# A change to a kernel

A Trainium2 kernel in Tile for eight cores. Each change is traced through the code before it is run; then its result is given, and at the end why.

## The inputs

From the reference program:

~~~python
D_MODEL = 1024
BATCH = 1
SEQ = 1024
DEPTH = 1
D_MIX = D_MODEL
RWKV_WIDTH = D_MIX // 2
RWKV_HEAD = 64
RWKV_HEADS = RWKV_WIDTH // RWKV_HEAD
GMLP_WIDTH = D_MIX - RWKV_WIDTH
GMLP_GROUPS = 8
GMLP_GROUP_DIM = GMLP_WIDTH // GMLP_GROUPS
CHUNK = 128
DECAY_LORA = 64
AAA_LORA = 64
GATE_LORA = 128
D_FF = 2816
RMS_EPS = 1e-6
GN_EPS = 64e-5
LN_EPS = 1e-5
FFN_RES_SCALE = 0.5
D_SHIFT = 3 * RWKV_WIDTH + DECAY_LORA + AAA_LORA + GATE_LORA
D_IN = D_SHIFT + 2 * GMLP_WIDTH
kernel_name = "hymba_rwkv7_gmlp_macaron"
_first_inputs = setup_float32
_narrow_inputs = setup_float32
~~~

The reference program's inputs, by name, type and shape, before any split over the cores:

~~~text
x: bfloat16 [1, 1024, 1024]
ffn1_norm: bfloat16 [1, 1024]
ffn1_w1: bfloat16 [1, 1024, 2816]
ffn1_w3: bfloat16 [1, 1024, 2816]
ffn1_w2: bfloat16 [1, 2816, 1024]
mix_norm: bfloat16 [1, 1024]
w_in: bfloat16 [1, 1024, 2816]
mu_shift: bfloat16 [1, 1792]
w0: bfloat16 [1, 512]
w_lora_up: bfloat16 [1, 64, 512]
a0: bfloat16 [1, 512]
a_lora_up: bfloat16 [1, 64, 512]
g_lora_up: bfloat16 [1, 128, 512]
k_k: bfloat16 [1, 512]
k_a: bfloat16 [1, 512]
r_k: bfloat16 [1, 8, 64]
gn_w: bfloat16 [1, 512]
gn_b: bfloat16 [1, 512]
sgu_ln_g: bfloat16 [1, 512]
sgu_ln_b: bfloat16 [1, 512]
sgu_w: bfloat16 [1, 8, 128, 128]
sgu_b: bfloat16 [1, 8, 128]
w_out: bfloat16 [1, 1024, 1024]
ffn2_norm: bfloat16 [1, 1024]
ffn2_w1: bfloat16 [1, 1024, 2816]
ffn2_w3: bfloat16 [1, 1024, 2816]
ffn2_w2: bfloat16 [1, 2816, 1024]
final_norm: bfloat16 [1024]
~~~

## The kernel

This version passes the check below. Parts that the changes do not touch are left out, as marked.

~~~python
from concourse import mybir
import concourse.bass as bass
import concourse.tile as tile
from concourse.replica_groups import get_cc_xor_peer_info
BF = mybir.dt.bfloat16
F32 = mybir.dt.float32
U16 = mybir.dt.uint16
ACT = mybir.ActivationFunctionType
ALU = mybir.AluOpType
AX = mybir.AxisListType.X
M8 = ("core_a", "core_b", "hbm")
GROUPS = [list(range(8))]
# ... lines 13 to 33 left out
def bc(ap, n):
    return ap.unsqueeze(1).broadcast_to([ap.shape[0], n, ap.shape[1]])
def bl(ap, n):
    return ap.unsqueeze(2).broadcast_to([ap.shape[0], ap.shape[1], n])
def kernel(tc, ins, outs):
    nc = tc.nc
    V, S, G, T, D = nc.vector, nc.scalar, nc.gpsimd, nc.tensor, nc.sync
    pid = D.partition_id()
    from contextlib import ExitStack
    with ExitStack() as es:
# ... lines 44 to 47 left out
        def bank(dt=F32):
            return pp.tile([128, 512 if dt == F32 else 1024], dt, name="bank", tag="bank")
        SYNC = mybir.DependencyInfo(mybir.DependencyClass.Sync, mybir.DependencyReason.DATA)
        xin = ins["x"][0]
        n1c = cp.tile([128, 8], BF, name="n1c")
        with nc.allow_non_contiguous_dma(reason="small"):
            D.dma_start(out=n1c[:], in_=ins["ffn1_norm"][0].rearrange("(k p) -> p k", p=128))
# ... lines 55 to 58 left out
        def load_ffn(n, after=None):
            class Q:
                def dma_start(self, **k):
                    i = nc.sync.dma_start(**k)
                    if after is not None:
                        tc.add_manual_dep(i.ins, after, SYNC, reason="after the exchanges")
# ... lines 65 to 68 left out
            s1 = ins[f"ffn{n}_w1"][0].rearrange("(k p) f -> p k f", p=128)
            s3 = ins[f"ffn{n}_w3"][0].rearrange("(k p) f -> p k f", p=128)
            cut = (0, 1, 2, 4, 6, 8) if n == 1 else (0, 8)
            for k0, k1 in zip(cut, cut[1:]):
                D.dma_start(out=w1[:, k0:k1, :], in_=s1[:, k0:k1, :])
                D.dma_start(out=w3[:, k0:k1, :], in_=s3[:, k0:k1, :])
# ... lines 75 to 77 left out
            D.dma_start(out=w2[:, 0:2, :], in_=ins[f"ffn{n}_w2"][0][0:256, :].rearrange("(k p) f -> p k f", p=128))
            D.dma_start(out=w2[0:96, 2, :], in_=ins[f"ffn{n}_w2"][0][256:352, :])
# ... lines 80 to 89 left out
        wsrc = ins["w_in"][0].rearrange("(k p) f -> p k f", p=128)
        mixg = cp.tile([128, 1024], BF, name="mixg")
        D.dma_start(out=mixg[:], in_=ins["mix_norm"][0:1, :].broadcast_to([128, 1024]))
        for a in range(0, 8, 2):
            D.dma_start(out=win[:, a:a + 2, :], in_=wsrc[:, a:a + 2, 0:1792])
        wba = wp.tile([128, 8, 672], BF, name="wba")
        hv = cp.tile([128, 10, 64], BF, name="hv")
        W0, A0, KK, KA, RK, GW, GB, MU = 0, 1, 2, 3, 4, 5, 6, 7
        for i, nm in enumerate(("w0", "a0", "k_k", "k_a", "r_k", "gn_w", "gn_b")):
            s = ins[nm][0] if nm == "r_k" else ins[nm]
            D.dma_start(out=hv[:, i, :], in_=s[0:1, :].broadcast_to([128, 64]))
        mus = ins["mu_shift"][0:1, 0:1536].rearrange("o (i h j) -> o i h j", i=3, h=8)
# ... lines 102 to 104 left out
        with nc.allow_non_contiguous_dma(reason="small"):
            D.dma_start(out=mul[:], in_=ins["mu_shift"][0, 1536:1792].rearrange("(k p) -> p k", p=128))
        wup = cp.tile([128, 128], BF, name="wup")
        G.memset(wup[:], 0.0)
        D.dma_start(out=wup[0:64, 0:64], in_=ins["w_lora_up"][0])
        D.dma_start(out=wup[64:128, 64:128], in_=ins["a_lora_up"][0])
        gup = cp.tile([128, 64], BF, name="gup")
        D.dma_start(out=gup[:], in_=ins["g_lora_up"][0])
        D.dma_start(out=wba[:], in_=wsrc[:, :, 1792:2464])
# ... lines 114 to 116 left out
        def late_loads(after):
            for i in (D.dma_start(out=wout[:], in_=ins["w_out"][0].rearrange("(k p) f -> p k f", p=128)),
                      D.dma_start(out=n2g[:], in_=ins["ffn2_norm"][0:1, :].broadcast_to([128, 1024])),
                      D.dma_start(out=fng[:], in_=ins["final_norm"][:].unsqueeze(0).broadcast_to([128, 1024]))):
                tc.add_manual_dep(i.ins, after, SYNC, reason="after the exchanges")
        lng = cp.tile([128, 512], BF, name="lng")
        D.dma_start(out=lng[:], in_=ins["sgu_ln_g"][0:1, :].broadcast_to([128, 512]))
        lnb = cp.tile([128, 512], BF, name="lnb")
        D.dma_start(out=lnb[:], in_=ins["sgu_ln_b"][0:1, :].broadcast_to([128, 512]))
        wsg = ap.tile([128, 8, 128], BF, name="wsg")
        D.dma_start(out=wsg[:], in_=ins["sgu_w"][0].rearrange("g t s -> t g s"))
        sgb8 = cp.tile([8, 128], BF, name="sgb8")
        D.dma_start(out=sgb8[:], in_=ins["sgu_b"][0])
        guph = cp.tile([128, 64], BF, name="guph")
        def sel(t, pat, cm, base, op, fill, src=None):
            G.affine_select(out=t, in_=src if src is not None else t, pattern=pat, compare_op=op, fill=fill, base=base, channel_multiplier=cm)
# ... lines 133 to 135 left out
        epsc = cp.tile([128, 4], F32, name="epsc")
        for i, e in enumerate((1e-6, 1e-5, 64e-5, 0.0)):
            V.memset(epsc[:, i:i + 1], e)
# ... lines 139 to 146 left out
        class Act:
            def _note(self, i):
                if acts["set"] is not None:
                    tc.add_manual_dep(i.ins, acts["set"], NOSYNC, reason="order")
                acts["prev"].append(i.ins.name)
                return i
            def activation(self, *a, **k):
                return self._note(nc.scalar.activation(*a, **k))
            def copy(self, *a, **k):
                return self._note(nc.scalar.copy(*a, **k))
            def mul(self, *a, **k):
                return self._note(nc.scalar.mul(*a, **k))
        S = Act()
        def act_set(name):
            p = nc.scalar.preload_act_table_set(name)
            for q in acts["prev"]:
                tc.add_manual_dep(p.ins, q, NOSYNC, reason="order")
            if not acts["prev"] and acts["set"] is not None:
                tc.add_manual_dep(p.ins, acts["set"], NOSYNC, reason="order")
            acts["prev"], acts["set"] = [], p.ins.name
        LNEXP, SILU, GELU = "natural_log_exp_and_others", "silu_and_others", "gelu_and_others"
        hT = [[ap.tile([128, 512], BF, name=f"hT{f}_{h}", tag=f"hT{f}_{h}") for h in range(2)] for f in range(3)]
        def up_wide(fw, rhs, th, mid=None):
            us = [(bank(), bank()) for _ in FT]
            for k in range(8):
                if mid is not None:
# ... lines 173 to 177 left out
        def up_one(fw, rhs, th, f):
            fo, fn = FT[f]
            u1, u3 = bank(), bank()
# ... lines 181 to 186 left out
        mark = {}
        def ffn_down_rs(w2):
# ... lines 189 to 194 left out
            with tc.collective(replica_groups=GROUPS, shared_outs=recv, sems=3) as cc:
                for q, (co, cw) in enumerate(PIECES):
                    for tt in range(8):
                        ps = bank()
# ... lines 199 to 203 left out
                        else:
                            mark["cast"] = V.tensor_scalar(part[q][:, tt, :], ps[:, 0:cw], 0.5, None, ALU.mult).ins.name
                    inc = cc.remote_dma_broadcast_einops(recv[q], part[q], remote_sem=cc.sems[q], rearrange="R p S f -> S p R f")
                    cc.wait_inc(cc.sems[q], inc, acquire=[recv[q]])
        def rms_scale(ss, n):
            rs = ap.tile([128, n], F32, name="rs", tag=f"rs{n}", bufs=2)
            S.activation(rs[:], ss, ACT.Ln, bias=epsc[:, 0:1])
            S.activation(rs[:], rs[:], ACT.Exp, scale=-0.5)
# ... lines 212 to 215 left out
        def stage1(h, kss):
            for ks in kss:
                bs = {k2: bank(BF) for k2 in ks}
                for i in range(4):
                    for k2 in ks:
                        for kk in range(2):
                            T.transpose(bs[k2][:, kk * 512 + i * 128: kk * 512 + (i + 1) * 128], xr[h * 4 + i][:, (k2 * 2 + kk) * 128:(k2 * 2 + kk + 1) * 128], idn[:])
                for k2 in ks:
                    for kk in range(2):
                        V.tensor_scalar(xT[h][:, k2 * 2 + kk, :], bs[k2][:, kk * 512:(kk + 1) * 512], n1f[:, k2 * 2 + kk:k2 * 2 + kk + 1], None, ALU.mult)
        def stage1_sq(h):
            ss = ap.tile([128, 4], F32, name="ss", tag="ss", bufs=2)
            for i in range(4):
                jk = ap.tile([128, 1024], BF, name="junk", tag="junk", bufs=2)
                S.activation(jk[:], xr[h * 4 + i], ACT.Square, scale=1.0 / 32, accum_out=ss[:, i:i + 1])
            return rms_scale(ss[:], 4)
        def stage1b(h, rs):
# ... lines 233 to 235 left out
            b = bank()
# ... lines 237 to 245 left out
        r1 = lambda k, th: xT[th][:, k, :]
        with tc.manual_schedule(engines={ET.PE, ET.Activation, ET.DVE}):
            act_set(LNEXP)
            wz = bank()
# ... lines 250 to 262 left out
            us = up_wide(f1, r1, 0, mid)
            stage1b(1, s1_)
            pend = list(us)
            for f in range(3):
                gated1(*pend.pop(0))
                pend.append(up_one(f1, r1, 1, f))
            for u in pend:
                gated1(*u)
        wbb = wp.tile([128, 8, 352], BF, name="wbb", tag="w1")
        D.dma_start(out=wbb[:], in_=wsrc[:, :, 2464:2816])
        ffn_down_rs(f1[2])
        act_set(LNEXP)
        def reduce_recv(q, res):
            b = bank()
# ... lines 277 to 281 left out
        def normed(src, pieces, gain, out, keep=None):
            ss = ap.tile([128, len(pieces)], F32, name="ss2", tag=f"ss2{len(pieces)}", bufs=2)
            xg = ap.tile([128, 1024], F32, name="xg", tag="xg")
            for q, (co, cw) in enumerate(pieces):
                jk = ap.tile([128, 1024], BF, name="junk", tag="junk", bufs=2)
                S.activation(jk[:, 0:cw], src[q], ACT.Square, scale=1.0 / 32, accum_out=ss[:, q:q + 1])
                V.tensor_tensor(xg[:, co:co + cw], src[q], gain[:, co:co + cw], ALU.mult)
            s1 = ap.tile([128, 1], F32, name="s1", tag="s1", bufs=2)
            V.tensor_reduce(s1[:], ss[:], AX, ALU.add)
            rs = rms_scale(s1[:], 1)
            if keep is not None:
# ... lines 293 to 295 left out
            S.activation(out[1], xg[:, 512:1024], ACT.Copy, scale=rs[:, 0:1])
            if keep is not None:
                for q, (co, cw) in enumerate(pieces[:-1]):
                    V.tensor_copy(keep[:, co:co + cw], src[q])
        def warm(n):
            b = bank()
            for i in range(n):
                T.matmul(b[:], lhsT=zero[:, 0:128], rhs=zero[:], start=i == 0, stop=i == n - 1)
        x1 = ap.tile([128, 1024], F32, name="x1", tag="x1")
        h2 = ap.tile([128, 1024], BF, name="h2", tag="h2")
        h2T = ap.tile([128, 8, 128], BF, name="h2T")
        def rms_late(get, pieces, gain, h, hT_, keep):
# ... lines 308 to 312 left out
            def gained(q):
# ... lines 314 to 316 left out
                S.activation(jk[:, 0:cw], src[q], ACT.Square, scale=1.0 / 32, accum_out=ss[:, q:q + 1])
            def turned(q):
                co, cw = pieces[q]
                b = bank(BF)
                for k in range(co // 128, (co + cw) // 128):
                    T.transpose(b[:, k * 128 - co:(k + 1) * 128 - co], h[:, k * 128:(k + 1) * 128], idn[:])
                o, i = hT_[:, co // 128:(co + cw) // 128, :], b[:, 0:cw].rearrange("p (k t) -> p k t", t=128)
                V.tensor_copy(o, i) if q == last else S.copy(o, i)
            src = [None] * n
            for q in range(n):
                src[q] = get(q)
                gained(q)
                if q:
                    turned(q - 1)
            turned(last)
            s1 = ap.tile([128, 1], F32, name="s1", tag="s1", bufs=2)
            V.tensor_reduce(s1[:], ss[:], AX, ALU.add)
            rs = rms_scale(s1[:], 1)
            rp = ap.tile([128, 2], BF, name="rp", tag="rp", bufs=2)
            V.tensor_copy(rp[:, 0:1], rs[:])
            V.tensor_tensor(rp[:, 1:2], rs[:], rp[:, 0:1], ALU.subtract)
            def kept():
                for q, (co, cw) in enumerate(pieces):
# ... lines 340 to 354 stand in the diff
        G.memset(onesr[:], 1.0)
        def tri(name, conds, val=1.0):
            t = cp.tile([128, 128], BF, name=name)
            G.memset(t[:], val)
            for cs, ct, b0 in conds:
                sel(t[:], [[ct, 128]], cs, b0, ALU.is_ge, 0.0)
            return t
        c_in = tri("c_in", [(-1, 1, 0)])
        c_ex = tri("c_ex", [(-1, 1, -1)])
        c_gt = tri("c_gt", [(1, -1, -1)])
        half = tri("half", [(-1, 0, 63)])
        l_in = cp.tile([128, 128], BF, name="l_in")
        G.tensor_tensor(l_in[:], c_in[:], half[:], ALU.subtract)
        l_ex = cp.tile([128, 128], BF, name="l_ex")
        G.tensor_tensor(l_ex[:], c_ex[:], half[:], ALU.subtract)
        hones = cp.tile([128, 2], BF, name="hones")
        G.tensor_copy(hones[:, 0:1], half[:, 0:1])
        G.tensor_tensor(hones[:, 1:2], onesr[:, 0:1], half[:, 0:1], ALU.subtract)
        dsh = cp.tile([128, 128], BF, name="dsh")
        G.memset(dsh[:], 0.0)
        sel(dsh[:], [[-1, 128]], 1, 1, ALU.not_equal, 1.0)
        sel(dsh[:], [[-1, 128]], 1, 0, ALU.not_equal, -1.0)
# ... lines 377 to 382 left out
        G.tensor_copy(mk2[:, 1, :], c_in[:])
# ... lines 384 to 393 left out
            m = cp.tile([128, n, b], BF, name=f"levT{b}")
            G.memset(m[:], 1.0)
            sel(m[:], [[-2 * b, n], [0, b]], 1, 0, ALU.is_ge, 0.0)
            sel(m[:], [[2 * b, n], [0, b]], -1, b - 1, ALU.is_ge, 0.0)
            levT[b] = m
        G.tensor_scalar(guph[:], gup[:], 0.5, None, ALU.mult)
        G.tensor_scalar(hv[:, KK, :], hv[:, KK, :], -1.0, None, ALU.mult)
        G.tensor_scalar(hv[:, KA, :], hv[:, KA, :], 0.5, None, ALU.mult)
        aup = cp.tile([128, 2, 64], BF, name="aup")
        dmu = cp.tile([128, 2, 128], BF, name="dmu")
        dmi = cp.tile([128, 2, 128], BF, name="dmi")
        muf = cp.tile([128, 2], F32, name="muf")
        G.tensor_copy(muf[:], mul[:])
        muc = cp.tile([128, 2], F32, name="muc")
        G.tensor_scalar(muc[:], muf[:], -1.0, 1.0, ALU.mult, ALU.add)
        for j in range(2):
            G.tensor_scalar(dmu[:, j, :], idn[:], muf[:, j:j + 1], None, ALU.mult)
            G.tensor_scalar(dmi[:, j, :], idn[:], muc[:, j:j + 1], None, ALU.mult)
        for i, mm_ in enumerate((muc, muf)):
            G.tensor_scalar(aup[64:128, i, :], wup[64:128, 64:128], mm_[64:128, 0:1], None, ALU.mult)
        wsT = cp.tile([128, 8, 128], BF, name="wsT")
        def spatial():
# ... lines 416 to 422 stand in the diff
        def to_T(src, nk, name):
            dst = ap.tile([128, nk, 128], BF, name=name)
            h = nk // 2
            for e in range(2):
                b = bank(BF)
                for k in range(h):
                    T.transpose(b[:, k * 128:(k + 1) * 128], src[:, (e * h + k) * 128:(e * h + k + 1) * 128], idn[:])
                o, i = dst[:, e * h:(e + 1) * h, :], b[:, 0:h * 128].rearrange("p (k t) -> p k t", k=h)
                S.copy(o, i) if e else V.tensor_copy(o, i)
            return dst
        def proj(c0, b=None, k0=0, k1=8, gm=False):
            b = b if b is not None else bank()
            for k in range(k0, k1):
                T.matmul(b[:], lhsT=h2T[:, k, :], rhs=(wba if gm else win)[:, k, c0:c0 + 512], start=k == 0, stop=k == 7)
            return b
        lor = ap.tile([128, 2, 128], BF, name="lor")
        prkv = ap.tile([128, 3, 8, 64], BF, name="prkv")
        rl = [ap.tile([128, 1025], BF, name=f"rl{j}") for j in range(2)]
        for j in range(2):
            G.memset(rl[j][:, 0:1], 0.0)
        rlv = [x[:, 1:1025].rearrange("p (r t) -> p r t", r=8) for x in rl]
        rr = ap.tile([128, 3, 8, 64], BF, name="rr")
        zall = [ap.tile([128, 8, 512], BF, name=f"zall{i}", tag=f"part{i}") for i in range(2)]
        for z in (zall[0][:], zall[1][:, 0:4, :]):
            tc.add_manual_dep(G.memset(z.bitcast(F32), 0.0).ins, mark["cast"], SYNC, reason="after the sends")
        for i in range(4):
            G.tensor_copy(zall[1][:, 4 + i, :].rearrange("p (c t) -> p c t", c=4), bc(idn[:], 4))
# ... lines 450 to 452 left out
        yall = ap.tile([128, 8, 64], BF, name="yall")
# ... lines 454 to 458 left out
        def v4(apx):
            return apx.rearrange("p (c j) -> p c j", c=4)
        def hvb(i):
            return bc(hv[:, i, :], 8)
# ... lines 463 to 468 left out
        R = [St(), St()]
        for g in range(2):
            R[g].g, R[g].c0 = g, 4 * g
        r0, r1 = R
        A = St()
# ... lines 474 to 476 left out
        def proj_ev(i, b, eng):
            if eng:
                S.activation(f3(prkv[:, i]), b[:], ACT.Copy, scale=rs2[:, 0:1])
            else:
                V.tensor_scalar(f3(prkv[:, i]), b[:], rs2[:, 0:1], None, ALU.mult)
        def gate_mm(g):
            R[g].gb = bank()
            T.matmul(R[g].gb[:], lhsT=dmi[:, 1, :], rhs=rl[1][:, 1 + g * 512:1 + (g + 1) * 512], start=True, stop=False)
            T.matmul(R[g].gb[:], lhsT=dmu[:, 1, :], rhs=rl[1][:, g * 512:(g + 1) * 512], start=False, stop=True)
        def gate_th(g):
            R[g].sg = t([128, 512], BF, "sg")
            S.activation(R[g].sg[:], R[g].gb[:], ACT.Tanh, scale=0.5)
        def gate_up():
            A.Lg = bank()
# ... lines 491 to 493 left out
        def gate_out():
            A.gt = t8(BF, "gt")
            S.copy(f3(A.gt[:]), A.Lg[:])
            A.gw = t8(BF, "gw")
            G.tensor_tensor(A.gw[:], A.gt[:], hvb(GW), ALU.mult)
        def decay_lora(g):
            b = bank()
# ... lines 501 to 504 left out
        def rate():
            b = bank()
            T.matmul(b[:], lhsT=onesr[64:65, :], rhs=hv[64:65, A0:A0 + 1, :].broadcast_to([1, 8, 64]), start=True, stop=False)
            for c in range(8):
                for i, o in enumerate((1, 0)):
                    T.matmul(b[:, c * 64:(c + 1) * 64], lhsT=rl[0][64:128, c * 128 + o:c * 128 + o + 128], rhs=aup[64:128, i, :], start=False, stop=c == 7 and i == 1)
            A.tha = ap.tile([128, 8, 64], F32, name="tha", tag="junk", bufs=2)
            S.activation(f3(A.tha[:]), b[:], ACT.Tanh, scale=0.5)
        def decay():
            b = bank()
# ... lines 515 to 518 left out
            S.activation(f3(A.thw[:]), b[:], ACT.Tanh, scale=0.5)
        def sig_w():
            A.sig = ap.tile([128, 8, 64], BF, name="sig", tag="hT2_0")
            V.tensor_scalar(A.sig[:], A.thw[:], 0.5, 0.5, ALU.mult, ALU.add)
        def neg_a():
            A.na = ap.tile([128, 8, 64], BF, name="na", tag="hT2_1")
            V.tensor_scalar(A.na[:], A.tha[:], -0.5, -0.5, ALU.mult, ALU.add)
        A.x = {}
        def shift_pm(i):
            V.tensor_tensor(A.pm[:, i], rr[:, i], hvb(MU + i), ALU.mult)
        def shift(i, eng=1):
            b = bank()
# ... lines 531 to 533 left out
            S.copy(f3(A.rkv[:, i]), b[:]) if eng else V.tensor_copy(f3(A.rkv[:, i]), b[:])
            A.x[i] = A.rkv[:, i]
        def t(shape, dt, name, bufs=2):
            return rw.tile(shape, dt, name=name, tag=name, bufs=bufs)
        def t8(dt, name):
            return t([128, 8, 64], dt, name, 1)
        def key_dir():
            V.tensor_tensor(A.nkk[:], A.x[1], hvb(KK), ALU.mult)
            S.activation(A.sq[:], A.nkk[:], ACT.Square)
        def key_sum():
            V.tensor_reduce(A.ss[:], A.sq[:], AX, ALU.add)
            V.tensor_scalar(A.ss[:], A.ss[:], 1e-24, None, ALU.max)
        def key_rs():
            S.activation(A.ss[:], A.ss[:], ACT.Ln, scale=float(2 ** 20))
            S.activation(A.ss[:], A.ss[:], ACT.Exp, scale=-0.5, bias=lnc[:, 0:1])
        def cums():
            sigf = f3(A.sig[:])
            A.Lr, A.La = bank(), bank()
            T.matmul(A.Lr[:], lhsT=l_in[:], rhs=sigf, start=True, stop=True)
            T.matmul(A.La[:], lhsT=l_ex[:], rhs=sigf, start=True, stop=True)
        def exps():
            ep = ap.tile([128, 4, 8, 64], BF, name="ep", tag="xg")
            A.eR, A.eI, A.eA, A.nkn = (ep[:, i] for i in range(4))
            S.activation(f3(A.eR), A.Lr[:], ACT.Exp, scale=KAPPA)
            S.activation(f3(A.eI), A.Lr[:], ACT.Exp, scale=-KAPPA)
            S.activation(f3(A.eA), A.La[:], ACT.Exp, scale=KAPPA)
        def cums2():
            A.Lc, A.em = bank(), bank()
            T.matmul(A.Lc[:], lhsT=c_gt[:], rhs=f3(A.sig[:]), start=True, stop=True)
            for c in range(8):
                T.matmul(A.em[0:64, c * 2:c * 2 + 2], lhsT=A.sig[:, c, :], rhs=hones[:], start=True, stop=True)
        def exps2():
            A.eC = t8(BF, "eC")
            S.activation(f3(A.eC[:]), A.Lc[:], ACT.Exp, scale=KAPPA)
            S.activation(f3(emd[:]), A.em[0:64, 0:16], ACT.Exp, scale=KAPPA)
        def k2_t1():
            A.t1 = ap.tile([128, 8, 64], F32, name="t1", tag="gv")
            kb = ap.tile([128, 2, 8, 64], BF, name="kb", tag="h2")
            A.k2, A.b_ = kb[:, 0], kb[:, 1]
            V.scalar_tensor_tensor(A.t1[:], A.tha[:], -1.0, hvb(KA), ALU.add, ALU.mult)
        def k2_mul():
            V.scalar_tensor_tensor(A.k2, A.t1[:], 1.0, A.x[1], ALU.add, ALU.mult)
        def a_dir():
            V.tensor_tensor(A.nkn, A.nkk[:], bl(A.ss[:], 64), ALU.mult)
            V.tensor_tensor(A.b_, A.nkn, A.na[:], ALU.mult)
        def tilde():
            A.rt, A.kt, A.bt = t8(BF, "rt"), t8(BF, "kt"), t8(BF, "bt")
            A.rhs = t([128, 2, 8, 64], BF, "rhs", 1)
# ... lines 582 to 588 stand in the diff
            b1, b2 = bank(BF), bank(BF)
            for x, b, o in ((A.bt[:], b2, 0), (A.rhs[:, 0], b1, 0), (A.rt[:], b1, 1), (A.kt[:], b2, 1)):
                for q in range(2):
                    T.transpose(b[:, (q * 2 + o) * 128:(q * 2 + o + 1) * 128], x[:, d.c0 + 2 * q:d.c0 + 2 * q + 2, :], idn[:])
            A.mark = S.copy(d.AR[:].rearrange("p q i t -> p (q i t)"), b1[:, 0:512]).ins.name
            V.tensor_copy(d.BK[:].rearrange("p q i t -> p (q i t)"), b2[:, 0:512])
        def pair_M(d):
            d.MN1 = t([128, 4, 2, 128], BF, "MN1")
            d.MN2 = t([128, 4, 2, 128], BF, "MN2")
            d.Tm, d.TT = tslot[2 * d.g], tslot[2 * d.g + 1]
            MN1e = d.MN1[:].rearrange("p (q e) i t -> p q e i t", e=2)
            for e in range(2):
                m = bank()
                pr = slice(e * 64, e * 64 + 64)
                for q in range(2):
                    T.matmul(m[:, q * 128:(q + 1) * 128], lhsT=d.BK[pr, q, 0, :], rhs=d.AR[pr, q, 0, :], start=True, stop=True)
                m2 = bank()
                for q in range(2):
                    T.matmul(m2[:, q * 128:(q + 1) * 128], lhsT=d.AR[pr, q, 0, :], rhs=d.BK[pr, q, 0, :], start=True, stop=True)
                S.copy(MN1e[:, :, e, 0, :], m[:, 0:256].rearrange("p (c t) -> p c t", c=2))
                V.copy_predicated(left(d.Tm.rearrange("p (q e) t -> p q e t", e=2)[:, :, e, :], 1, 0), lev[1][:].unsqueeze(1).broadcast_to([128, 2, 64, 1]).bitcast(U16),
                                  left(m2[:, 0:256].rearrange("p (c t) -> p c t", c=2), 1, 0))
        def pair_M2(d):
            V.copy_predicated(left(d.TT, 1, 1), m4(levT[1], 1).bitcast(U16), left(d.MN1[:, :, 0, :], 1, 1))
        def pair_N(d, which, i, o, msk):
            out = []
            for e in range(2):
                h = {}
                def mm(e=e, h=h):
                    h["m"] = bank()
# ... lines 619 to 621 left out
                def ev(e=e, h=h):
                    de = getattr(d, which)[:].rearrange("p (q e) i t -> p q e i t", e=2)
                    V.tensor_tensor(de[:, :, e, o, :], h["m"][:, 0:256].rearrange("p (c t) -> p c t", c=2), bc(msk[:], 2), ALU.mult)
                out.append((mm, ev))
            return out
        def u2_in(d):
            b = bank()
            for c in range(4):
                T.matmul(b[:, c * 64:(c + 1) * 64], lhsT=d.MN2[:, c, 0, :], rhs=A.x[2][:, d.c0 + c, :], start=True, stop=True)
            S.copy(A.rhs[:, 1, d.c0:d.c0 + 4], v4(b[:, 0:256]))
        def pool_a():
            A.bp, A.kp = t8(BF, "bp"), t8(BF, "kp")
            G.tensor_tensor(A.kp[:], A.k2, A.eC[:], ALU.mult)
            G.tensor_tensor(A.bp[:], A.b_, A.eC[:], ALU.mult)
            A.rk = t8(F32, "rk")
            G.tensor_tensor(A.rk[:], A.x[0], A.k2, ALU.mult)
            G.tensor_tensor(A.rk[:], A.rk[:], hvb(RK), ALU.mult)
            A.dD = t([64, 8, 64], F32, "dD", 1)
            G.tensor_tensor(A.dD[:], bc(idn[0:64, 0:64], 8), bl(emd[:, :, 1], 64), ALU.mult)
        def bonus():
            bs_ = t([128, 8], F32, "bns", 1)
            V.tensor_reduce(bs_[:], A.rk[:], AX, ALU.add)
            gb = t8(F32, "gb")
            G.tensor_tensor(gb[:], A.x[2], bl(bs_[:], 64), ALU.mult)
            G.tensor_tensor(gb[:], gb[:], hvb(GB), ALU.add)
            A.gbf = gb
        def bonus_gate():
            A.gb = t8(BF, "gbb")
            G.tensor_tensor(A.gb[:], A.gbf[:], A.gt[:], ALU.mult)
        LV = (2, 4, 8, 16, 32, 64)
        def level(li, pe=(), dve=(), act=()):
            b = LV[li]
            dve = list(dve)
            yt, yb, zp = {}, {}, {}
            for d in R:
                zp[d.g] = bank()
                for c in range(4):
                    T.matmul(zp[d.g][:, c * 64:(c + 1) * 64], lhsT=d.MN1[:, c, 0, :], rhs=left(d.Tm, b, 0)[:, c], start=True, stop=True)
            for f in pe:
                f()
            for d in R:
                if b < 64:
                    yt[d.g] = bank()
                    T.matmul(yt[d.g][:, 0:256], lhsT=idn[:], rhs=left(d.Tm, b, 0), start=True, stop=False)
                yb[d.g] = bank()
                if d.g == 1 and b < 64:
                    T.matmul(yb[1][:, 0:256], lhsT=idn[:], rhs=left(d.TT, b, 1), start=True, stop=False)
                V.tensor_tensor(left(zslot[li * 2 + d.g], b, 0), zp[d.g][:, 0:256].rearrange("p (c n b) -> p c n b", c=4, b=b), m4(lev[b], b), ALU.mult)
            if b < 64:
                for d in R:
                    zs = zslot[li * 2 + d.g]
                    for c in range(4):
                        T.matmul(yt[d.g][:, c * 64:(c + 1) * 64], lhsT=d.TT[:, c, :], rhs=left(zs, b, 0)[:, c], start=False, stop=c == 3)
                    S.copy(left(d.Tm, b, 0), yt[d.g][:, 0:256].rearrange("p (c n b) -> p c n b", c=4, b=b))
            if dve:
                dve.pop(0)()
            for d in R:
                zs = zslot[li * 2 + d.g]
                on_dve = d.g == 0 or b == 64
                for c in range(4):
                    T.matmul(yb[d.g][:, c * 64:(c + 1) * 64], lhsT=zs[:, c, :], rhs=left(d.TT, b, 1)[:, c], start=on_dve and c == 0, stop=c == 3)
                o, i = left(d.TT, b, 1), yb[d.g][:, 0:256].rearrange("p (c n b) -> p c n b", c=4, b=b)
                if on_dve:
                    V.tensor_tensor(o, i, o, ALU.add)
                else:
                    S.copy(o, i)
            for f in act:
                f()
            for f in dve:
                f()
        def wu(d):
            d.WU = t([128, 4, 2, 64], BF, "WU")
            for h in range(2):
                b = bank()
                for c in range(2 * h, 2 * h + 2):
                    T.matmul(b[:, (c % 2) * 128:(c % 2 + 1) * 128], lhsT=d.TT[:, c, :], rhs=A.rhs[:, :, d.c0 + c, :], start=True, stop=True)
                o, i = d.WU[:, 2 * h:2 * h + 2].rearrange("p c i j -> p (c i j)"), b[:, 0:256]
                S.copy(o, i) if h else V.tensor_copy(o, i)
        def states_in(d):
            WU = d.WU
            nq = 4 - d.g
            d.PT = t([64, 4, 64], BF, "PT")
            d.Q = t([64, 4, 64], F32, "Q")
            b1 = bank()
            for c in range(4):
                T.matmul(b1[0:64, 256 + c * 64:256 + (c + 1) * 64], lhsT=A.bp[:, d.c0 + c, :], rhs=WU[:, c, 1, :], start=True, stop=False)
                T.matmul(b1[0:64, 256 + c * 64:256 + (c + 1) * 64], lhsT=A.kp[:, d.c0 + c, :], rhs=A.x[2][:, d.c0 + c, :], start=False, stop=True)
            for c in range(4):
                T.matmul(b1[0:64, c * 64:(c + 1) * 64], lhsT=WU[:, c, 0, :], rhs=A.bp[:, d.c0 + c, :], start=True, stop=True)
            V.tensor_tensor(d.Q[:, 0:nq], v4(b1[0:64, 256:512])[:, 0:nq], bl(emd[:, d.c0 + 1:d.c0 + 1 + nq, 0], 64), ALU.mult)
            V.tensor_tensor(d.PT[:], v4(b1[0:64, 0:256]), A.dD[:, d.c0:d.c0 + 4], ALU.add)
        def out_g(d):
            d.GT = t([64, 4, 128], BF, "GT")
            b2 = bank()
            for c in range(4):
                T.matmul(b2[0:64, c * 128:(c + 1) * 128], lhsT=d.WU[:, c, 0, :], rhs=d.MN1[:, c, 1, :], start=True, stop=False)
                T.matmul(b2[0:64, c * 128:(c + 1) * 128], lhsT=A.rt[:, d.c0 + c, :], rhs=idn[:], start=False, stop=True)
# ... lines 719 to 727 stand in the diff
            d, c = R[(n - 1) // 4], (n - 1) % 4
            X[n] = t([64, 64], BF, "X", 4)
            if n == 1:
                V.tensor_copy(X[n][:], d.Q[:, c, :])
            else:
                xb = bank()
                T.matmul(xb[0:64, 0:64], lhsT=d.PT[:, c, :], rhs=X[n - 1][:], start=True, stop=True)
# ... lines 735 to 760 stand in the diff
        A.rkv = ap.tile([128, 3, 8, 64], BF, name="rkv")
        A.nkk = ap.tile([128, 8, 64], BF, name="nkk")
        A.sq = ap.tile([128, 8, 64], F32, name="sq")
        A.ss = ap.tile([128, 8], F32, name="kss")
        with tc.collective(replica_groups=GROUPS, shared_outs=[rlv[0], rlv[1], rr[:, 0], rr[:, 1], rr[:, 2]], sems=5) as cc, \
                tc.manual_schedule(engines={ET.PE, ET.Activation, ET.DVE}):
            def lora(j):
                b = bank()
                for k in range(8):
                    T.matmul(b[:, 0:128], lhsT=win[:, k, 1536 + j * 128:1536 + (j + 1) * 128], rhs=h2T[:, k, :], start=k == 0, stop=k == 7)
                return b
            def lora_ev(j, b):
                V.tensor_tensor(lor[:, j, :], b[:, 0:128], rsx[:], ALU.mult)
                ex_bcast(cc, j, rlv[j], lor[:, j, :], repeat="R p f -> S p R f")
            a2a = dict(rearrange="R p S f -> S p R f")
            act_set(GELU)
            lb = lora(0)
            bk = proj(512, None, 0, 4)
            rb = bank()
            for i in range(2):
                T.matmul(rb[:, 0:128], lhsT=rp2[:, i:i + 1].broadcast_to([128, 128]), rhs=idn[:], start=i == 0, stop=i == 1)
            rsx = ap.tile([128, 128], F32, name="rsx")
            V.tensor_copy(rsx[:], rb[:, 0:128])
            lora_ev(0, lb)
            kept1()
            proj_ev(1, proj(512, bk, 4, 8), 1)
            ex_bcast(cc, 2, rr[:, 1], prkv[:, 1], **a2a)
# ... lines 788 to 830 stand in the diff
            act_set(GELU)
# ... lines 832 to 852 stand in the diff
            gate_th(0)
            level(3, [N2A[3][0], N1R[0][0]], [N2A[3][1], N1R[0][1]], [])
            gate_mm(1)
            gate_th(1)
            ln_sq()
            u2_in(r0)
            u2_in(r1)
            level(4, [N1R[1][0], N1R[2][0]], [N1R[1][1], N1R[2][1]], [])
            gate_up()
            gate_out()
# ... lines 863 to 869 stand in the diff
            V.tensor_scalar(gv[:], gv[:], lst[:, 1:2], lst[:, 3:4], ALU.add, ALU.mult)
            G.tensor_tensor(gv[:], gv[:], lng[:], ALU.mult)
            vn = ap.tile([128, 512], BF, name="vn")
            G.tensor_tensor(vn[:], gv[:], lnb[:], ALU.add)
            states_in(r0)
            step(1)
            out_g(r0)
            bonus()
            bonus_gate()
            step(2)
            states_in(r1)
            x2b = [bank(), bank()]
            fill = []
            for q, xx in enumerate((x1h, x1l)):
                for dh in range(2):
                    fill.append((x2b[dh][:], idn[:], xx[:, dh * 512:(dh + 1) * 512], q == 0))
            def filler(n):
# ... lines 887 to 938 stand in the diff
            cc.wait_inc(cc.sems[0], inc, acquire=[yr[:]])
        with tc.manual_schedule(engines={ET.PE, ET.Activation, ET.DVE}):
            warm(4)
            yrT = to_T(yr[:].rearrange("p h j -> p (h j)"), 4, "yrT")
            for dh in range(2):
                for k in range(4):
                    T.matmul(x2b[dh][:], lhsT=yrT[:, k, :], rhs=wout[:, k, dh * 512:(dh + 1) * 512], start=False, stop=k == 3)
            x2 = ap.tile([128, 1024], F32, name="x2", tag="x1")
            h3 = ap.tile([128, 1024], BF, name="h3", tag="h2")
            H2 = ((0, 512), (512, 512))
            normed([x2b[0][:], x2b[1][:]], H2, n2g, [h3[:, 0:512], h3[:, 512:1024]], x2)
            warm(5)
            h3T = to_T(h3, 8, "h3T")
            warm(5)
        x2h, x2l = two_terms(x2, "x2")
        act_set(SILU)
        hat = [ap.tile([128, 2, 8, 256], BF, name=f"ha{i}", tag=f"actT{i}") for i in range(2)]
        ha = [hat[i // 2][:, i % 2] for i in range(4)]
        with tc.collective(replica_groups=GROUPS, shared_outs=ha, sems=4) as cc:
            for i in range(4):
                inc = cc.remote_dma_broadcast_einops(ha[i], h3T[:, i * 2:(i + 1) * 2, :].rearrange("p k t -> p (k t)"), remote_sem=cc.sems[i], repeat="R p f -> S p R f")
                cc.wait_inc(cc.sems[i], inc, acquire=[ha[i]])
# ... lines 961 to 964 left out
        f2 = load_ffn(2, A.mark)
# ... lines 966 to 997 left out
~~~

## The check

Each version is built for the chip and then run in the instruction-level simulator with its race detector on. The run must end, and the outputs must be finite and agree with the reference within bounds. A version can fail by a data race, a semaphore race, a deadlock, NaN or inf, wrong values, a read of memory that it has not written, or a refusal by the build. The simulator fills memory that was never written with NaN and refuses most reads of bytes that still belong to an earlier tile. Tile gives a tile its slot at its first write; tiles of one tag take their slots in the order in which the code first writes them, while other ready work may be reordered; a deadlock over slots is found when the kernel is built. The race detector takes semaphore waits and drains, with what follows from them, as order. Queue order serves between TensorE's matmuls and transposes, except in the row-tile case below; on another engine it does not order a compute instruction's write after an earlier compute instruction's read, whatever the distance. It also counts as data races, when nothing orders them, two engines on one PSUM bank and 32-partition quadrant, reads included; two matmuls from different row tiles of one tiling mode into one bank and quadrant; and two Pool instructions in which different Q7 cores both read or both write the same 16 partitions, the cores being counted from each operand's start partition. A wait on an engine's compute instruction covers its earlier compute instructions. Most reads of SBUF or PSUM bytes last written under another tensor's name are refused, padding included.

## Change 1, to the kernel above

~~~diff
--- before.py
+++ after.py
@@ -340,15 +340,16 @@
                     V.tensor_copy(keep[:, co:co + cw], src[q])
             return rs, rp, kept
         with tc.manual_schedule(engines={ET.PE, ET.Activation, ET.DVE}):
-            warm(8)
             def x1b(q):
                 co, cw = PIECES[q]
                 return reduce_recv(q, [xo[:, co:co + cw]])[:, 0:cw]
             rs2, rp2, kept1 = rms_late(x1b, PIECES, mixg, h2, h2T, x1)
-        def two_terms(x, name):
+        def two_terms(x, name, after=None):
             hi = ap.tile([128, 1024], BF, name=f"{name}h", tag="xh")
             lo_ = ap.tile([128, 1024], BF, name=f"{name}l", tag="xl")
-            G.tensor_copy(hi[:], x[:])
+            i = G.tensor_copy(hi[:], x[:])
+            if after is not None:
+                tc.add_manual_dep(i.ins, after, SYNC, reason="after the exchanges")
             G.tensor_tensor(lo_[:], x[:], hi[:], ALU.subtract)
             return hi, lo_
         onesr = cp.tile([128, 128], BF, name="onesr")
@@ -416,7 +417,8 @@
             wsb = bank(BF)
             for g in range(8):
                 T.transpose(wsb[:, g * 128:(g + 1) * 128], wsg[:, g, :], idn[:])
-            V.tensor_tensor(wsT[:], wsb[:].rearrange("p (g t) -> p g t", g=8), bc(c_in[:], 8), ALU.mult)
+            S.copy(wsT[:].rearrange("p g t -> p (g t)"), wsb[:])
+            G.tensor_tensor(wsT[:], wsT[:], bc(c_in[:], 8), ALU.mult)
         g8 = cp.tile([8, 8, 64], BF, name="g8")
         G.memset(g8[:], 1.0)
         sel(g8[:], [[-1, 8], [0, 64]], 1, 0, ALU.is_equal, 0.0)
@@ -582,7 +584,7 @@
             V.tensor_tensor(A.bt[:], A.b_, A.eI, ALU.mult)
             V.tensor_tensor(A.rhs[:, 0], A.nkn, A.eA, ALU.mult)
             V.tensor_tensor(A.rt[:], A.x[0], A.eR, ALU.mult)
-            V.tensor_tensor(A.kt[:], A.k2, A.eI, ALU.mult)
+            G.tensor_tensor(A.kt[:], A.k2, A.eI, ALU.mult)
         def pair_T(d):
             d.AR = t([128, 2, 2, 128], BF, "AR")
             d.BK = t([128, 2, 2, 128], BF, "BK")
@@ -719,9 +721,10 @@
             S.copy(d.GT[:], b2[0:64, :].rearrange("p (c t) -> p c t", c=4))
         def out_in(d):
             d.yb = bank()
+            d.y3 = bank() if d.g else d.yb
             for c in range(4):
-                o = d.yb[:, c * 64:(c + 1) * 64]
-                T.matmul(o, lhsT=d.MN1[:, c, 1, :], rhs=d.WU[:, c, 1, :], start=c == 0, stop=False)
+                o = (d.yb if c < 3 else d.y3)[:, c * 64:(c + 1) * 64]
+                T.matmul(o, lhsT=d.MN1[:, c, 1, :], rhs=d.WU[:, c, 1, :], start=c == 0 or (d.g == 1 and c == 3), stop=False)
                 T.matmul(o, lhsT=d.MN2[:, c, 1, :], rhs=A.x[2][:, d.c0 + c, :], start=False, stop=False)
         X = {}
         def step(n):
@@ -735,26 +738,29 @@
                 V.scalar_tensor_tensor(X[n][:], xb[0:64, 0:64], emd[:, n, 0:1], d.Q[:, c, :], ALU.mult, ALU.add)
         def out_mm(n):
             d, c = R[n // 4], n % 4
-            T.matmul(d.yb[:, c * 64:(c + 1) * 64], lhsT=d.GT[:, c, :], rhs=X[n][:], start=False, stop=c == 3)
+            T.matmul((d.yb if c < 3 else d.y3)[:, c * 64:(c + 1) * 64], lhsT=d.GT[:, c, :], rhs=X[n][:], start=False, stop=c == 3 or (d.g == 1 and c == 2))
         def gn_stats(d, q0, q1):
             if q0 == 0:
                 d.gst, d.gmv = t([128, 4, 6], F32, "gst"), t([128, 4, 2], F32, "gmv")
+                d.grs, d.yc = t([128, 4], F32, "grs"), t([128, 4, 64], F32, "yc")
             for q in range(q0, q1):
-                V.bn_stats(d.gst[:, q, :], d.yb[:, q * 64:(q + 1) * 64])
-        def gn_rs(d):
-            for q in range(4):
+                V.bn_stats(d.gst[:, q, :], (d.yb if q < 3 else d.y3)[:, q * 64:(q + 1) * 64])
+            for q in range(q0, q1):
                 V.bn_aggr(d.gmv[:, q, :], d.gst[:, q, :])
-            d.grs = t([128, 4], F32, "grs")
-            S.activation(d.grs[:], d.gmv[:, :, 1], ACT.Ln, bias=epsc[:, 2:3])
-            S.activation(d.grs[:], d.grs[:], ACT.Exp, scale=-0.5)
-        def gn_sub(d):
-            d.yc = t([128, 4, 64], F32, "yc")
-            V.tensor_tensor(d.yc[:], v4(d.yb[:, 0:256]), bl(d.gmv[:, :, 0], 64), ALU.subtract)
-        def gn_mid(d, E):
-            E.tensor_tensor(d.yc[:], d.yc[:], A.gw[:, d.c0:d.c0 + 4], ALU.mult)
-        def gn_out(d, E):
-            E.tensor_tensor(d.yc[:], d.yc[:], bl(d.grs[:], 64), ALU.mult)
-            E.tensor_tensor(yall[:, d.c0:d.c0 + 4, :], d.yc[:], A.gb[:, d.c0:d.c0 + 4], ALU.add)
+            S.activation(d.grs[:, q0:q1], d.gmv[:, q0:q1, 1], ACT.Ln, bias=epsc[:, 2:3])
+            S.activation(d.grs[:, q0:q1], d.grs[:, q0:q1], ACT.Exp, scale=-0.5)
+        def gn_rest(d, q0, q1, E):
+            a, b = d.c0 + q0, d.c0 + q1
+            yc = d.yc[:, q0:q1]
+            V.tensor_tensor(yc, v4(d.yb[:, 0:256])[:, q0:q1], bl(d.gmv[:, q0:q1, 0], 64), ALU.subtract)
+            E.tensor_tensor(yc, yc, A.gw[:, a:b], ALU.mult)
+            E.tensor_tensor(yc, yc, bl(d.grs[:, q0:q1], 64), ALU.mult)
+            E.tensor_tensor(yall[:, a:b, :], yc, A.gb[:, a:b], ALU.add)
+        def gn_last(d):
+            yc = d.yc[:, 3, :]
+            V.tensor_scalar(yc, d.y3[:, 192:256], d.gmv[:, 3, 0:1], d.grs[:, 3:4], ALU.subtract, ALU.mult)
+            V.tensor_tensor(yc, yc, A.gw[:, 7], ALU.mult)
+            V.tensor_tensor(yall[:, 7, :], yc, A.gb[:, 7], ALU.add)
         gu = ap.tile([128, 512], BF, name="gu")
         lst = ap.tile([128, 4], F32, name="lst")
         A.pm = ap.tile([128, 3, 8, 64], BF, name="pm")
@@ -788,43 +794,52 @@
             br = proj(0)
             decay_lora(0)
             decay_lora(1)
-            b = proj(1024, None, 0, 4)
+            rate()
+            spatial()
             shift_pm(1)
             proj_ev(0, br, 0)
             ex_bcast(cc, 3, rr[:, 0], prkv[:, 0], **a2a)
             shift(1, 0)
             decay()
-            rate()
+            neg_a()
+            b = proj(1024)
+            key_dir()
             act_set(LNEXP)
-            proj(1024, b, 4, 8)
             lora_b = lora(1)
             winbox.__exit__(None, None, None)
             rw = es.enter_context(tc.sbuf_pool(name="rw", bufs=2, reuse_waits="tile"))
-            key_dir()
             sig_w()
             cums()
+            k2_t1()
             key_sum()
             exps()
             key_rs()
-            neg_a()
-            k2_t1()
             shift_pm(0)
             shift(0)
             proj_ev(2, b, 1)
             ex_bcast(cc, 4, rr[:, 2], prkv[:, 2], **a2a)
             lora_ev(1, lora_b)
-            x1h, x1l = two_terms(x1, "x1")
             k2_mul()
             a_dir()
+            bu = proj(0, gm=True)
+            gv = ap.tile([128, 512], F32, name="gvv", tag="gvv")
+            bv = {}
+            def pv(k0, k1):
+                if k0 == 0:
+                    bv["b"] = bank()
+                for k in range(k0, k1):
+                    T.matmul(bv["b"][:, 0:160], lhsT=h2T[:, k, :], rhs=wba[:, k, 512:672], start=k == 0, stop=False)
+                    T.matmul(bv["b"][:, 160:512], lhsT=h2T[:, k, :], rhs=wbb[:, k, :], start=False, stop=k == 7)
+            pv(0, 8)
             tilde()
-            bu = proj(0, gm=True)
             pair_T(r0)
             late_loads(A.mark)
+            x1h, x1l = two_terms(x1, "x1", A.mark)
             pair_T(r1)
+            pair_M(r0)
+            pair_M(r1)
             cums2()
             exps2()
-            pair_M(r0)
-            pair_M(r1)
             pair_M2(r0)
             pair_M2(r1)
             pool_a()
@@ -832,21 +847,13 @@
             N2A = pair_N(r0, "MN2", 1, 0, c_ex) + pair_N(r1, "MN2", 1, 0, c_ex)
             N1R = pair_N(r0, "MN1", 0, 1, c_in) + pair_N(r1, "MN1", 0, 1, c_in)
             N2R = pair_N(r0, "MN2", 1, 1, c_in) + pair_N(r1, "MN2", 1, 1, c_in)
-            gv = ap.tile([128, 512], F32, name="gv", tag="gv")
-            bv = {}
-            def pv(k0, k1):
-                if k0 == 0:
-                    bv["b"] = bank()
-                for k in range(k0, k1):
-                    T.matmul(bv["b"][:, 0:160], lhsT=h2T[:, k, :], rhs=wba[:, k, 512:672], start=k == 0, stop=False)
-                    T.matmul(bv["b"][:, 160:512], lhsT=h2T[:, k, :], rhs=wbb[:, k, :], start=False, stop=k == 7)
             def ln_sq():
                 V.tensor_scalar(lst[:, 1:2], lst[:, 0:1], -1.0 / 512, None, ALU.mult)
                 ljk = ap.tile([128, 512], BF, name="ljk", tag="s2", bufs=2)
                 S.activation(ljk[:], gv[:], ACT.Square, bias=lst[:, 1:2], accum_out=lst[:, 2:3])
-            level(0, [lambda: pv(0, 4)], [], [lambda: S.activation(gu[:], bu[:], ACT.Gelu, scale=rs2[:, 0:1])])
+            level(0, [], [], [lambda: S.activation(gu[:], bu[:], ACT.Gelu, scale=rs2[:, 0:1])])
             shift_pm(2)
-            level(1, [lambda: pv(4, 8), N2A[0][0]], [N2A[0][1]], [lambda: S.activation(gv[:], bv["b"][:], ACT.Gelu, scale=rs2[:, 0:1], accum_out=lst[:, 0:1])])
+            level(1, [N2A[0][0]], [N2A[0][1]], [lambda: S.activation(gv[:], bv["b"][:], ACT.Gelu, scale=rs2[:, 0:1], accum_out=lst[:, 0:1])])
             shift(2)
             level(2, [N2A[1][0], N2A[2][0]], [N2A[1][1], N2A[2][1]], [])
             gate_mm(0)
@@ -863,7 +870,6 @@
             act_set(LNEXP)
             S.activation(lst[:, 3:4], lst[:, 2:3], ACT.Ln, scale=1.0 / 512, bias=epsc[:, 1:2])
             S.activation(lst[:, 3:4], lst[:, 3:4], ACT.Exp, scale=-0.5)
-            spatial()
             level(5, [N1R[3][0], N2R[0][0]], [N1R[3][1], N2R[0][1]], [])
             wu(r0)
             wu(r1)
@@ -887,52 +893,45 @@
                 for _ in range(n):
                     o, l, r, st = fill.pop(0)
                     T.matmul(o, lhsT=l, rhs=r, start=st, stop=False)
-            filler(1)
+            out_in(r0)
             step(3)
             out_g(r1)
             N2R[1][0]()
             N2R[1][1]()
-            filler(1)
-            out_in(r0)
+            step(4)
             out_mm(1)
-            step(4)
             b = bank()
             T.matmul(b[:], lhsT=sgb8[:], rhs=g8[:].rearrange("p g d -> p (g d)"), start=True, stop=False)
+            step(5)
+            out_mm(2)
+            out_mm(3)
             for g in range(8):
                 T.matmul(b[:, g * 64:(g + 1) * 64], lhsT=wsT[:, g, :], rhs=vn[:, g * 64:(g + 1) * 64], start=False, stop=g == 7)
-            out_mm(2)
-            out_mm(3)
-            step(5)
+            N2R[2][0]()
+            N2R[2][1]()
+            step(6)
+            N2R[3][0]()
+            N2R[3][1]()
+            out_in(r1)
+            gn_stats(r0, 0, 4)
+            step(7)
+            out_mm(4)
+            out_mm(5)
+            out_mm(6)
+            out_mm(7)
             yg = ap.tile([128, 512], BF, name="yg")
+            gn_rest(r0, 0, 4, G)
+            gn_stats(r1, 0, 3)
+            gn_stats(r1, 3, 4)
+            gn_rest(r1, 0, 3, V)
+            gn_last(r1)
             V.tensor_tensor(yg[:], b[:], gu[:], ALU.mult)
-            filler(1)
-            N2R[2][0]()
-            N2R[3][0]()
-            step(6)
-            N2R[2][1]()
-            N2R[3][1]()
+            filler(4)
             ygT = to_T(yg, 4, "ygT")
             for dh in range(2):
                 for k in range(4):
                     fill.append((x2b[dh][:], ygT[:, k, :], wout[:, 4 + k, dh * 512:(dh + 1) * 512], False))
-            filler(1)
-            step(7)
-            out_in(r1)
-            out_mm(4)
-            out_mm(5)
-            out_mm(6)
-            out_mm(7)
-            gn_stats(r0, 0, 4)
-            gn_rs(r0)
-            gn_sub(r0)
-            gn_mid(r0, G)
-            gn_out(r0, G)
             filler(8)
-            gn_stats(r1, 0, 4)
-            gn_rs(r1)
-            gn_sub(r1)
-            gn_mid(r1, V)
-            gn_out(r1, V)
         yr = ap.tile([128, 8, 64], BF, name="yr")
         with tc.collective(replica_groups=GROUPS, shared_outs=[yr[:]], sems=1) as cc:
             inc = cc.remote_dma_broadcast_einops(yr[:], yall[:], remote_sem=cc.sems[0], rearrange="R p S f -> S p R f")
~~~

### Trace

1. The hunks in order.
   - `warm(8)` goes (one bank of dummy matmuls), and `two_terms` gains `after`, a Sync dependency on the Pool copy.
   - `spatial` evacuates `wsb` by `S.copy` into `wsT`, then a Pool multiply by `c_in`.
   - `A.kt` moves from Vector to Pool.
   - `out_in`, `out_mm`: column block c=3 of r1 goes to a new bank `d.y3`.
   - `gn_*` are rewritten by ranges: `gn_stats`, `gn_rest`, `gn_last` (tiles `gst`, `gmv`, `grs`, `yc`).
   - Middle: `rate`, `spatial`, `neg_a`, `k2_t1`, `key_dir`, `proj(1024)`, `two_terms`, `cums2` and `exps2` move; `bu` and `pv(0, 8)` come before `tilde`; `gv` gets tag `gvv`.
   - Levels 0 and 1 lose the `pv` calls; the late `spatial()` goes.
   - Tail: `out_in(r0)`, `out_mm`, `step`, `N2R` and `filler` are reordered.

2. `spatial`: `S.copy(wsT[:].rearrange("p g t -> p (g t)"), wsb[:])` reads PSUM on ScalarE, which the Trainium skill's PSUM page allows for any dtype. The Pool multiply then has operands `wsT` and `c_in`, both SBUF, so GpSimd's ban on PSUM is respected. `wsg` is loaded well before. `wsT` is read by the SGU matmuls only in the tail. `G.tensor_tensor(A.kt[:], A.k2, A.eI, ...)` also has three SBUF operands, with `k2_mul` and `exps` ahead of it. Both close.

3. `two_terms(x1, "x1", A.mark)`: `A.mark` is the name of an `S.copy` in `pair_T`. When the call is reached, `pair_T(r0)` has set it. That copy depends on the transposes of `A.rhs` and `A.rt`, and nothing there needs `x1h`. The readers of `x1h` and `x1l` are the fillers, now at the end. No cycle.

4. Moved producers. `neg_a` reads `A.tha`, which `rate()` now writes earlier. `k2_t1` reads `A.tha` as well. `key_dir` reads `A.x[1]`, set by `shift(1, 0)`. `b = proj(1024)` and `lora(1)` both read `win` before `winbox.__exit__`. `cums2` reads `A.sig` from `sig_w`; `pool_a` reads `A.eC` and `emd` after `exps2`. `A.t1` keeps tag `gv`, while `gv` has `gvv`, so no slot is shared between them. All close.

5. Could the earlier `bu` and `bv` exhaust the banks? PSUM has eight per partition. The pool line is left out, so eight is the ceiling assumed.
   - Level 0 holds `bu`, `bv`, two `zp`, two `yt` and two `yb`: eight.
   - `bu` ends at level 0's `act`. Level 1 holds `bv`, one N2A bank, two `zp`, two `yt` and two `yb`: again eight.
   - Level 2: two N2A banks plus six, eight.
   The old order reached the same eight at level 0, since `pv(0, 4)` opened its bank there. Around `pair_T` and `pair_M`, `bu` and `bv` sit beside transients only. No excess appears.

6. Accumulation in `out_in`. For r1, c=0 has `start=True` in `d.yb`, and c=3 has `start=True` in `d.y3`. The cleared zero regions are in different banks, so neither group loses its bits. For r0, `d.y3 = d.yb` and only c=0 starts. `out_mm(7)` writes `d.y3`, columns 192:256, which `gn_last` reads. Closes.

7. X slots, four of them: X[5] takes X[1]'s, whose last reader `out_mm(1)` stands before `step(5)`. X[6] needs `out_mm(2)`, before `step(6)`. X[7] needs `out_mm(3)`, before `step(7)`. No deadlock there.

8. Tail order: who writes what `out_in(r0)` reads? The sequence is now:
   - `out_in(r0)`
   - `step(3)`, `out_g(r1)`
   - `N2R[1][0]()`, `N2R[1][1]()`

   `out_in(r0)` runs c=0..3 and issues `T.matmul(o, lhsT=d.MN2[:, c, 1, :], ...)`. The half `MN2[:, c, 1, :]` is written only by the `ev` of `N2R = pair_N(r0, "MN2", 1, 1, c_in) + pair_N(r1, ...)`: `V.tensor_tensor(de[:, :, e, o, :], ...)` with o=1. `pair_N` returns two entries per group, so `N2R[0]` is r0 with e=0 and `N2R[1]` is r0 with e=1. The view `(q e)` gives c = 2q + e. `N2R[0]` therefore fills c=0 and 2, `N2R[1]` fills c=1 and 3.

9. Is `N2R[1]` called earlier somewhere? `N2R[0]` runs in `level(5, [N1R[3][0], N2R[0][0]], [N1R[3][1], N2R[0][1]], [])`. Levels 2, 3 and 4 carry N2A and N1R. Between level 5 and the tail stand `wu`, the LN lines, `states_in`, `step(1)`, `out_g(r0)`, `bonus`, `bonus_gate`, `step(2)`, `states_in(r1)` and the `x2b`, `fill` and `filler` lines, none of which is `N2R[1]`. The hunks and the printed lines join up there without a gap, so no unseen call fits there. The removed lines had `out_in(r0)` after `N2R[1][1]()`.

10. Could other bytes have been put there? `d.MN2 = t([128, 4, 2, 128], BF, "MN2")` is a fresh tile per group in `rw`. N2A, with o=0, fills `MN2[:, :, 0, :]` only. No memset of it is printed. At c=1, the read of `MN2[:, 1, 1, :]` precedes any write of those bytes; c=3 is the same. Dependencies follow the order of the code and PE is under `manual_schedule`, so the matmul cannot move behind the later DVE write; that write instead waits on the read. The pool `rw` is opened just after `winbox` closes, so the bytes may belong to an earlier tile or be unwritten. Either way the read is not valid. The fault is certain.

11. Remaining places: `out_in(r1)` follows `N2R[2]` and `N2R[3]`, and `N1R[2]`, `N1R[3]` are done in levels 4 and 5, so r1 is in order. `gn_last` reads `d.grs[:, 3:4]`, written by `gn_stats(r1, 3, 4)`. `filler(4)` drains the four identity entries and `filler(8)` the eight output ones. `gn_rest(r0, 0, 4, G)` does its PSUM read on Vector; its Pool operands are SBUF.

12. Weighing: slots, banks and engine legality close. The one fault is that `out_in(r0)` reads `MN2` of r0 at c=1 and c=3, second half, before `N2R[1]` writes it, on every schedule. If the simulator let the bytes through, NaN or wrong values would follow, but the read itself comes first. The forecast is a failure by a read of memory not yet written, or still holding another tile's data.

Verdict before the run: it reads memory that it has not written, or goes out of bounds (chance of passing: 3 in 100).

### Result

The version read memory that it had not written, or went out of bounds.

~~~text
concourse.bass_interp.WorkerFailure: Worker process crashed during simulation: 1 (exit code 1), 2 (exit code 1), 3 (exit code 1), 4 (exit code 1), 5 (exit code 1), 6 (exit code 1), 7 (exit code 1), 8 (exit code 1)
Worker 1 raised RuntimeError: Attempt to read data for sbuf tensor MN2_1042 (id: 142) accessed memory that's potentially conflicting with
- win_140 (line 86, id: 13)
(The other workers' errors are in this exception's `raised`, and on stderr.)
~~~

## Trying a fix

Steps 8 to 10 found it: MN2_1042 is the MN2 tile that out_in(r0) reads before N2R[1] fills c=1 and c=3, and win_140 from line 86 last held those bytes. Moving out_in(r0) behind N2R[1][1]() restores the order; out_in(r1) already follows its writers.

~~~diff
--- before.py
+++ after.py
@@ -894,9 +894,9 @@
                     o, l, r, st = fill.pop(0)
                     T.matmul(o, lhsT=l, rhs=r, start=st, stop=False)
-            out_in(r0)
             step(3)
             out_g(r1)
             N2R[1][0]()
             N2R[1][1]()
+            out_in(r0)
             step(4)
             out_mm(1)
~~~

All four second halves of r0's MN2 are then written before out_in(r0), and out_mm(1) still follows it and precedes step(5), so the four X slots turn over. The bank of d.yb opens later, which adds no pressure. The remaining risk is a second fault in the reordered middle or tail that this read hid, such as a race or slot wait resting on left-out lines; the printed counts close. Chance of passing: 80 in 100.

The patched version passed the check.

The pass confirms that calling `out_in(r0)` behind `N2R[1][1]()` removes the refused read, and no further failure appeared in that check. The patched version was not run on a chip. The patch cures the fault: the data exist before the read. It gives up only the early place of `out_in(r0)`, ahead of `step(3)` and `out_g(r1)`. The change's other hunks were not tested one by one.

## Why change 1 failed

The rule that decides the case is the check's refusal of a read of bytes last written under another tensor's name. Pool `rw` opens just after `winbox.__exit__`, so the second halves of r0's `MN2` at c=1 and c=3, which `N2R[1]` has not yet filled when `out_in(r0)` reads them, still carry the bytes of `win`. Before the change, `out_in(r0)` stood after `N2R[1][1]()`, which protected it.

A chip's results would likely be wrong too (not run): by the code the c=1 and c=3 matmuls would take leftover bytes as weights into `d.yb`, and so into `yall`.

The trace in hindsight. The forecast was right, by the real cause. Steps 8 to 10 decided it and hold. Step 9's claim that no unseen call fits holds, because the hunks and printed lines join up through that stretch.

Step 10 left open whether the bytes were unwritten or an earlier tile's; the message settles it as an earlier tile's. Step 5 rested on a left-out pool line, taking eight banks as the ceiling, and its counts of eight at levels 0, 1 and 2 recount correctly. The patched version differs from the failing one only in where `out_in(r0)` stands, so its pass leaves no second failure in that check.

To carry over. When a consumer is moved up past closures that fill a tile in parts, list which closure writes each index the consumer reads, and confirm every one of them is called earlier in the new order.
